# A change to a kernel

A Trainium2 kernel in raw Bass for eight cores. Each change is traced through the code before it is run; then its result is given, and at the end why.

## The inputs

From the reference program:

~~~python
D_MODEL = 1024
BATCH = 1
SEQ = 1024
DEPTH = 1
D_MIX = D_MODEL
CONV_WIDTH = D_MIX // 2
CONV_K = 3
ATTN_HEADS = 8
HEAD_DIM = 64
ATTN_WIDTH = ATTN_HEADS * HEAD_DIM
IDX_HEADS = 8
IDX_DIM = 64
TOPK_MAX = 256
Q_BLOCK = 128
GROUP_DIM = 64
N_GROUPS = D_MIX // GROUP_DIM
NORM_EPS = 1e-6
NEG_INF = -1e30
IN_SPLIT_SIZES = (CONV_WIDTH, CONV_WIDTH, CONV_WIDTH, CONV_WIDTH,
                  ATTN_WIDTH, ATTN_WIDTH, ATTN_WIDTH, ATTN_WIDTH,
                  IDX_HEADS * IDX_DIM, IDX_DIM, IDX_HEADS)
IN_COLS = sum(IN_SPLIT_SIZES)
kernel_name = "hybrid_shortconv_dsa_alibi_adaln"
_drawn_inputs = setup_inputs
def setup_inputs(seed: int = 0) -> dict:
    key = jax.random.key(seed)
    ks = jax.random.split(key, 12)
    f32 = jnp.float32
    x = jax.random.normal(ks[0], (BATCH, SEQ, D_MODEL), f32)
    c = jax.random.normal(ks[1], (BATCH, D_MODEL), f32)
    w_ada = jax.random.normal(ks[2], (DEPTH, D_MODEL, 3 * D_MODEL), f32) * (0.5 * D_MODEL ** -0.5)
    b_ada = jax.random.normal(ks[3], (DEPTH, 3 * D_MODEL), f32) * 0.02
    w_in = jax.random.normal(ks[4], (DEPTH, D_MODEL, IN_COLS), f32) * (D_MODEL ** -0.5)
    conv_w = jax.random.normal(ks[5], (DEPTH, CONV_K, CONV_WIDTH), f32) * (CONV_K ** -0.5)
    conv_b = jax.random.normal(ks[6], (DEPTH, CONV_WIDTH), f32) * 0.02
    idx_k_gain = 1.0 + 0.02 * jax.random.normal(ks[7], (DEPTH, IDX_DIM), f32)
    idx_k_bias = 0.02 * jax.random.normal(ks[8], (DEPTH, IDX_DIM), f32)
    mix_norm_gain = 1.0 + 0.02 * jax.random.normal(ks[9], (DEPTH, D_MIX), f32)
    w_out = jax.random.normal(ks[10], (DEPTH, D_MIX, D_MODEL), f32) * (D_MIX ** -0.5)
    final_gain = 1.0 + 0.02 * jax.random.normal(ks[11], (D_MODEL,), f32)
    return {"x": x, "c": c, "w_ada": w_ada, "b_ada": b_ada, "w_in": w_in,
            "conv_w": conv_w, "conv_b": conv_b, "idx_k_gain": idx_k_gain,
            "idx_k_bias": idx_k_bias, "mix_norm_gain": mix_norm_gain,
            "w_out": w_out, "final_gain": final_gain}
def setup_inputs(seed=0):
    import zlib
    import numpy as np
    out = dict(_drawn_inputs(seed))
    spreads = {}
    factors = {'conv_b': 8.0,
     'idx_k_gain': 4.777,
     'idx_k_bias': 5.523,
     'mix_norm_gain': 8.0,
     'final_gain': 2.824}
    for name, (base, spread) in spreads.items():
        noise = np.random.default_rng([zlib.crc32(name.encode()), seed]).standard_normal(out[name].shape)
        drawn = base * np.exp(spread * noise) if base else spread * noise
        out[name] = __import__('jax').numpy.asarray(drawn.astype(out[name].dtype))
    for name, factor in factors.items():
        out[name] = (out[name] * factor).astype(out[name].dtype)
    return out
~~~

## The kernel

This version passes the check below. Parts that the changes do not touch are left out, as marked.

~~~python
from contextlib import ExitStack
import concourse.bass as bass
from concourse import mybir
CORES = 8
P = 128
S = 1024
DM = 1024
KT = DM // P
NT = S // P
HALF = 512
HD = 64
HEADS = 8
PAIRS = HEADS // 2
GROUPS = HALF // HD
CT = HALF // P
TOPK = min(256, S // 4)
BITS = 31
EPS = 1e-6
NEG = -1e30
SLOPE = [2.0 ** (-8.0 * (i + 1) / HEADS) for i in range(HEADS)]
ATT_SCALE = HD ** -0.5
IDX_SCALE = (HD ** -0.5) * (HEADS ** -0.5)
OWN = S - P
HALO = 2
CW = P + HALO
COL = {"cb": 0, "cc": 512, "cx": 1024, "cz": 1536, "q": 2048, "k": 2560, "v": 3072, "az": 3584, "qi": 4096}
COL_KI = 4608
KIW = HD + HEADS
V_C, V_SCALE, V_SHIFT, V_CW, V_CB, V_GAIN, V_KG, V_KB, V_OWN, V_END = 0, 8, 16, 24, 36, 40, 48, 49, 50, 52
# ... lines 30 to 33 left out
ALU = mybir.AluOpType
ACT = mybir.ActivationFunctionType
SLAB = 1024
SLOTS = 5
STREAM = (["k0", "k1"] + [f"qi{i}" for i in range(4)] + ["k3"]
          + [f"{n}{i}" for n in ("az", "cz", "cb", "q") for i in range(4)] + [f"g{i}" for i in range(KT)]
          + [n for t in range(CT) for n in (f"cc{t}", f"cx{t}")] + [f"wo{i}" for i in range(3)])
APART = [f"wo{i}" for i in range(3, KT)]
PLACE = {n: i for i, n in enumerate(STREAM + APART)}
SPLIT = {n: i for i, n in enumerate(n for n in STREAM if n[0] not in "gw")}
USED = {n: i for i, n in enumerate(["k0", "k1"] + [f"qi{i}" for i in range(4)] + ["k2"] + list(SPLIT)[6:])}
TAKEN = {1: 0, 0: 1, 2: 2, 3: 3}
def build(nc, xt, xo, vecs, w_ki, w_ada, w_v, w_k2, stream, gate_bias, fgain_in, out):
    with ExitStack() as ctx:
        def sb(name, shape, dt, stack=ctx):
            return stack.enter_context(nc.sbuf_tensor(name, shape, dt))
        def ps(name, shape):
            return ctx.enter_context(nc.psum_tensor(name, shape, F32))
        def sem(name):
            return ctx.enter_context(nc.semaphore(name))
        def region(*spec):
            with ExitStack() as st:
                return [sb(name, shape, dt, st) for name, shape, dt in spec]
# ... lines 57 to 61 left out
        k_raw, k_sq, z_k, ki_s, qi2, qi_raw, _, over_first = region(
            ("k_raw", [P, S], F32), ("k_sq", [P, NT, HD], F32), ("z_k", [P, NT, HD], F32), ("ki_s", [P, S], F32R),
            ("qi2", [P, PAIRS, 2, 2, P], F32R), ("qi_raw", [P, S], F32), ("before_over", [P, S], F32),
            ("over_first", [P, S], BF16))
# ... lines 66 to 84 left out
        (r_all,) = region(("r_all", [P, S], F32))
        over, c_b = region(("over", [P, S], BF16), ("c_b", [P, HALF], F32))
# ... lines 87 to 89 left out
        z_gate = sb("z_gate", [P, 2, HALF], F32)
# ... lines 91 to 117 left out
        def row(t, r, width=HALF):
            return t[:, r, 0:width]
        def rows2(t, r):
            return t[:, r:r + 2, 0:HALF]
# ... lines 122 to 131 left out
        ps_p = ps("ps_p", [P, 2, HALF])
        ps_m = ps("ps_m", [P, 2, HALF])
# ... lines 134 to 162 left out
        w_used = sem("w_used")
# ... lines 164 to 188 left out
        rel_added = sem("rel_added")
# ... lines 190 to 192 left out
        z_tanh = sem("z_tanh")
        z_done = sem("z_done")
        cb_copied = sem("cb_copied")
# ... lines 196 to 201 left out
        q_scaled = sem("q_scaled")
# ... lines 203 to 252 left out
        bv_taken = sem("bv_taken")
        bv_spread = sem("bv_spread")
        bv_copied = sem("bv_copied")
        o_shifted = sem("o_shifted")
        block = ctx.enter_context(nc.Block())
        def loaded(name):
            if name in APART:
                return apart_in[APART.index(name)], 16
            i = PLACE[name]
            return w_loaded[i % SLOTS], 16 * (i // SLOTS + 1)
        def part(ring, name, **shape):
            form = "p (k n) -> p k n" if shape else None
            if name == "k2":
                slab = (k2_raw if ring is ring_raw else k2_hi if ring is ring_hi else k2_lo)[:]
            elif name in APART:
                at = APART.index(name)
                if at == 4:
                    return late_a[:, KT - 1, :].rearrange("p (k n) -> p k n", k=2)
                return (late_b[:, 2:4, HALF:S], late_b[:, 4:6, HALF:S], late_b[:, 6:8, HALF:S], late_a[:, 0:2, HALF:S])[at]
            else:
                slab = ring[:, PLACE[name] % SLOTS, :]
            return slab.rearrange(form, **shape) if form else slab
        def in_halves(t):
            return t.rearrange("p (h n) -> p h n", h=2)
        def bank_of_k(c):
            return (in_halves(ps_l[:, 1, :]), ps_p[:], ps_m[:], in_halves(ps_l[:, 1, :]))[c]
        def bank_of_score(i):
            return (ps_p[:], in_halves(ps_l[:, 0, :]), in_halves(ps_l[:, 1, :]))[i % 3]
        def sq_slot(kt):
            return 1 + (kt - 1) % 3 if kt else 0
        def own_tok(kt, a):
            return h_own[:, kt, a, HALO:CW]
        def rows_of(e):
            return slice(e * HD, (e + 1) * HD)
        def cols(half):
            return slice(half * HALF, (half + 1) * HALF)
        def bank_of_v(t):
            return ps_m[:, t, :] if t < 2 else ps_l[:, (t - 2) % 4 // 2, cols(t % 2)]
        def doubled(t):
            return t.rearrange("p (g c n) -> p g c n", c=2, n=HD)
        def ki_parts(a):
            return ps_l[:, 0, :].rearrange("p (t a n) -> p t a n", t=NT, a=2)[:, :, a, :]
        def two_pairs(t, half):
            return t[:, half, :].rearrange("p (g e n) -> p g e n", g=2, e=2)
        def groups(t):
            return t.rearrange("p (g n) -> p g n", n=HD)
        def key_view(c, e, high):
            rows = rows_of(e if high else 1 - e)
            return k_s[rows, 2 * c + e, :].rearrange("p (h n) -> p h n", h=2)
        @block.sync
        def _(sp):
            sp.dma_start(vec[:], vecs).then_inc(vec_in, 16)
            def load_x(kt):
                sp.dma_start(x_in[:, kt, :], xt[:, kt, :]).then_inc(x_loaded[kt], 16)
            def load(name):
                i = PLACE[name]
                if i >= SLOTS:
                    before = STREAM[i - SLOTS]
                    if before in SPLIT:
                        sp.wait_ge(w_used, USED[before] + 1)
                    else:
                        sp.wait_ge(gate_added, int(before[1:]) + 1)
                sp.dma_start(ring_raw[:, i % SLOTS, :], stream[i]).then_inc(w_loaded[i % SLOTS], 16)
            def load_ada(a, kt):
                if a == 1:
                    sp.wait_ge(mod_made, kt + 1)
                sp.dma_start(ada[:, kt, :], w_ada[a, kt]).then_inc(ada_in[kt], 16)
# ... lines 320 to 346 left out
            load("qi2")
            load_ada(1, 6)
            load_ada(1, 7)
            load("qi3")
            load("k3")
            for i in range(4):
                sp.wait_ge(mod_made, KT + i + 1)
                sp.dma_start(wv_raw[:, 2 * i:2 * i + 2, :], w_v[:, 2 * i:2 * i + 2, :]).then_inc(v_in[i], 16)
            for name in STREAM[PLACE["k3"] + 1:]:
                if name == "g0":
                    sp.wait_ge(gate_cleared, 1)
                    sp.dma_start(gate_part[0:1], gate_bias.rearrange("(a h n) -> a h n", a=1, h=2)).then_inc(bias_in, 16)
                if name == "wo0":
                    sp.wait_ge(v_mm, NT)
                    sp.wait_ge(selected, 1)
                    for at, apart in enumerate(APART):
                        sp.dma_start(part(ring_raw, apart), stream[PLACE[apart]].rearrange("p (k n) -> p k n", k=2)
                                     ).then_inc(apart_in[at], 16)
                load(name)
# ... lines 366 to 375 left out
        def _(pool):
            G = nc.gpsimd
            steps = [0]
            def link(ins):
                steps[0] += 1
                ins.then_inc(const_step, 1)
                pool.wait_ge(const_step, steps[0])
# ... lines 383 to 392 left out
            for base in (0, -HD):
                link(G.affine_select(out=centre[:, 0, :], in_=centre[:, 0, :], compare_op=ALU.not_equal, fill=1.0 - 1.0 / HD,
                                     base=base, pattern=[[-1, HD]], channel_multiplier=1))
            def slab_low(name):
                pool.wait_ge(w_high, SPLIT[name] + 1)
                G.tensor_tensor(part(ring_lo, name), part(ring_raw, name), part(ring_hi, name).bitcast(F32),
                                ALU.subtract).then_inc(w_low, 1)
# ... lines 400 to 414 left out
            G.memset(bits[:, BITS:BITS + 1], 0)
            slab_low("k1")
            pool.wait_ge(mod_made, KT + 4)
            for i in range(4):
                slab_low(f"qi{i}")
            pool.wait_ge(k2_high, 1)
            G.tensor_tensor(k2_lo[:], k2_raw[:], k2_hi[:].bitcast(F32), ALU.subtract).then_inc(k2_low, 1)
            slab_low("k3")
            for i in range(4):
                pool.wait_ge(wv_high, i + 1)
                two = slice(2 * i, 2 * i + 2)
                G.tensor_tensor(wv_lo[:, two, :], wv_raw[:, two, :], wv_hi[:, two, :].bitcast(F32),
                                ALU.subtract).then_inc(wv_low, 1)
            for group in ("az", "cz", "cb"):
                for i in range(4):
                    slab_low(f"{group}{i}")
            pool.wait_ge(w_used, USED["k3"] + 1)
            pool.wait_ge(v_mm, NT // 2)
            G.memset(gate_part, 0.0).then_inc(gate_cleared, 1)
            G.iota(neg_dist, pattern=[[HALF, 2], [1, HALF]], base=-OWN, channel_multiplier=-1,
                   allow_small_or_imprecise_dtypes=True).then_inc(dist_made, 1)
            for i in range(4):
                slab_low(f"q{i}")
            pool.wait_ge(bias_in, 16)
            for k in range(KT):
                pool.wait_ge(gate_scaled, k + 1)
                if k > 0:
                    pool.wait_ge(gate_added, k)
                G.tensor_tensor(gate_part, gate_part, part(ring_raw, f"g{k}", k=2, n=HALF), ALU.add).then_inc(gate_added, 1)
            def conv_product(t):
                pool.wait_ge(conv_copied, t + 1)
                G.tensor_tensor(conv_in[:, t % 2, :, 0, :], conv_in[:, t % 2, :, 0, :], conv_in[:, t % 2, :, 1, :],
                                ALU.add).then_inc(conv_added, 1)
                pool.wait_ge(conv_added, t + 1)
                G.tensor_tensor(u[:, t * CW:(t + 1) * CW], conv_in[:, t % 2, 0, 0, :], conv_in[:, t % 2, 1, 0, :],
                                ALU.mult).then_inc(u_made, 1)
                pool.wait_ge(u_made, t + 1)
                before = u[:, t * CW:t * CW + HALO]
                G.tensor_scalar(before, before, own[:, 1:2], 0.0, ALU.mult, ALU.add).then_inc(u_clear, 1)
            def conv_taps(t):
                pool.wait_ge(u_clear, t + 1)
                pool.wait_ge(conv_first, t + 1)
                for j in range(2):
# ... lines 458 to 461 left out
                    G.tensor_scalar(tap_out, u[:, t * CW + j:t * CW + j + P], vec[:, tap:tap + 1], 0.0, ALU.mult,
                                    ALU.add).then_inc(conv_scaled, 1)
                    pool.wait_ge(conv_scaled, n + 1)
                    dst = conv_t[:, t * P:(t + 1) * P]
                    G.tensor_tensor(dst, dst, tap_out, ALU.add).then_inc(conv_tap, 1)
            for name in ("cc0", "cx0", "cc1", "cx1"):
                slab_low(name)
# ... lines 469 to 481 left out
        def _(act):
            A = nc.scalar
            act.wait_ge(vec_in, 16)
            A.activation(silu_c[:, 0, :], vec[:, V_C:V_C + KT], ACT.Tanh, scale=0.5).then_inc(silu_tanh, 1)
            def square(kt):
                act.wait_ge(x_loaded[kt], 16)
                if kt >= 4:
                    act.wait_ge(x_summed, kt - 3)
                A.activation(sq[:, sq_slot(kt), :], x_in[:, kt, :], ACT.Square).then_inc(x_sq, 1)
            def scaled_high(kt):
                act.wait_ge(mod_made, kt + 1)
                A.activation(h_hi[:, kt, :], x_in[:, kt, :], ACT.Copy, scale=mod[:, 0, kt:kt + 1]).then_inc(h_high, 1)
            def slab_high(name):
                act.wait_ge(*loaded(name))
                A.activation(part(ring_hi, name), part(ring_raw, name), ACT.Copy).then_inc(w_high, 1)
# ... lines 497 to 525 left out
            def keys_high(c):
                act.wait_ge(k_scaled, TAKEN[c] + 1)
                for e in range(2):
                    A.activation(key_view(c, e, True), bank_of_k(c)[rows_of(e), :, :], ACT.Copy).then_inc(k_high, 1)
            def own_shifted(kt):
                if kt == 0:
                    act.wait_ge(own_scaled, 1)
                act.wait_ge(mod_made, KT + kt + 1)
                A.activation(h_raw[:, kt, 0, :], h_raw[:, kt, 0, :], ACT.Identity, scale=mod[:, 0, kt:kt + 1],
                             bias=mod[:, 1, kt:kt + 1]).then_inc(own_made, 1)
            def turned_high(dst, src, turned, done):
                for half in range(2):
                    act.wait_ge(turned, half + 1)
                    A.activation(dst[:, 2 * half:2 * half + 2, :, 0, :], two_pairs(src, half), ACT.Copy).then_inc(done, 1)
            def values_weight_high(i):
                act.wait_ge(v_in[i], 16)
                act.wait_ge(mod_made, KT + 4 + i + 1)
                two = slice(2 * i, 2 * i + 2)
                A.activation(wv_hi[:, two, :], wv_raw[:, two, :], ACT.Copy).then_inc(wv_high, 1)
            def own_halves_high(a):
                act.wait_ge(own_made, 4 * a + 4)
                four = slice(4 * a, 4 * a + 4)
                A.activation(h_own[:, four, 1, :], h_raw[:, four, 0, :], ACT.Copy).then_inc(own_high, 1)
            for kt in range(4):
                own_shifted(kt)
            act.wait_ge(k_raw_made, 1)
            A.activation(ps_l[:, 0, :], silu_row[:], ACT.Copy).then_inc(silu_moved, 1)
            slab_high("qi0")
            own_halves_high(0)
# ... lines 555 to 568 left out
            act.wait_ge(ki_var, 1)
            A.activation(root_k[:, 0, :], kvar[:], ACT.Sqrt, scale=1.0 / HD, bias=eps[:, 0:1]).then_inc(ki_root, 1)
            act.wait_ge(w_used, USED["qi3"] + 1)
            A.activation(doubled(qi_raw[:]), groups(ps_p[:, 0, :]).unsqueeze(2).to_broadcast([P, HEADS, 2, HD]),
                         ACT.Copy).then_inc(qi_copied, 1)
            A.activation(shift2[:, :, 0], mod[:, 1, :], ACT.Copy).then_inc(shift_high, 1)
            act.wait_ge(ki_turned, 1)
            for half in range(2):
                A.activation(ki_s[0:HD, cols(half)], ps_l[0:HD, 0, cols(half)], ACT.Identity,
                             bias=vec[0:HD, V_KB:V_KB + 1]).then_inc(ki_high, 1)
            turned_high(qi2, ps_p, qi_turned, qi_high)
            slab_high("k3")
            for i in range(HEADS):
                act.wait_ge(scored, i + 1)
                A.activation(bank_of_score(i), bank_of_score(i), ACT.Relu).then_inc(relu_done, 1)
                if i == 0:
                    values_weight_high(0)
                if i == 3:
                    values_weight_high(1)
                if i == 5:
                    values_weight_high(2)
            values_weight_high(3)
            keys_high(2)
            for i in range(4):
                slab_high(f"az{i}")
            def value_high(t):
                act.wait_ge(v_mm, t + 1)
                if t == 0:
                    act.wait_ge(rel_added, HEADS)
                A.activation(v_s[:, t, :, 0:HD], groups(bank_of_v(t)), ACT.Copy, scale=root[:, 1, t:t + 1]).then_inc(v_high, 1)
            def gate_tanh(j, last):
                act.wait_ge(w_used, USED[last] + 1)
                A.activation(z_gate[:, j, :], ps_m[:, j, :], ACT.Tanh, scale=0.5).then_inc(z_tanh, 1)
            def gate_slab(k):
                act.wait_ge(*loaded(f"g{k}"))
                A.activation(part(ring_raw, f"g{k}"), part(ring_raw, f"g{k}"), ACT.Copy,
                             scale=silu_c[:, 2, k:k + 1]).then_inc(gate_scaled, 1)
            slab_high("cz0")
            keys_high(3)
            value_high(0)
            value_high(1)
            slab_high("cz1")
            slab_high("cz2")
            gate_tanh(0, "az3")
            slab_high("cz3")
            slab_high("cb0")
            value_high(2)
            slab_high("cb1")
            slab_high("cb2")
            gate_tanh(1, "cz3")
            slab_high("cb3")
            slab_high("q0")
            value_high(3)
            slab_high("q1")
            slab_high("q2")
            act.wait_ge(w_used, USED["cb3"] + 1)
            A.activation(c_b[:], ps_p[:, 0, :], ACT.Copy).then_inc(cb_copied, 1)
            slab_high("q3")
            value_high(4)
            for k in range(KT - 3):
                gate_slab(k)
            value_high(5)
            for k in range(KT - 3, KT):
                gate_slab(k)
            slab_high("cc0")
            slab_high("cx0")
            slab_high("cc1")
            value_high(6)
            act.wait_ge(bv_summed, 1)
            A.activation(b_v2[0:2, :], ps_p[0:2, 0, :], ACT.Copy).then_inc(bv_taken, 1)
            slab_high("cx1")
            slab_high("cc2")
            value_high(7)
            turned_high(q2, ps_m, q_turned, q_high)
            act.wait_ge(bv_spread, 1)
            A.activation(b_v, ps_p[:, 1, :], ACT.Copy).then_inc(bv_copied, 1)
            def softmax_exp(h):
                act.wait_ge(masked, h + 1)
                A.activation(logit[:, h % 2, :], logit[:, h % 2, :], ACT.Exp, scale=-1.0, bias=neg_max[:, h:h + 1],
                             accum_out=w_sum[:, h:h + 1]).then_inc(exp_done, 1)
            def conv_copy(t):
                act.wait_ge(w_used, USED[f"cx{t}"] + 1)
                if t >= 2:
                    act.wait_ge(u_made, t - 1)
                src = ps_p[:, :, 0:2 * CW]
                A.activation(conv_in[:, t % 2].rearrange("p a c n -> p a (c n)"), src, ACT.Copy).then_inc(conv_copied, 1)
            conv_copy(0)
            slab_high("cx2")
# ... lines 657 to 659 left out
            def turned_p_high(h):
                for half in range(2):
                    act.wait_ge(p_turned, 2 * h + half + 1)
                    if h >= 2:
                        act.wait_ge(pv_done, h - 1)
                    A.activation(pt[:, h % 2, 0, cols(half)], ps_l[:, 1, cols(half)], ACT.Copy).then_inc(pt_high, 1)
            def mixed(n, first, last, bank):
                act.wait_ge(y_turned, n + 1)
                for kt in range(first, last):
                    A.activation(yt[:, kt, :], bank[:, (kt - first) * P:(kt - first + 1) * P], ACT.Copy,
                                 scale=half_gain[:, kt:kt + 1]).then_inc(y_ready, 1)
            def attention_root(pr):
                act.wait_ge(var_done, 2 * (pr + 1) + (1 if pr >= 2 else 0))
                for h in (2 * pr, 2 * pr + 1):
                    last = A.activation(rs[:, 0, 1, h:h + 1], var[:, 1, h:h + 1], ACT.Sqrt, scale=1.0 / HD,
                                        bias=tiny[:, h:h + 1])
                last.then_inc(rs_root, 1)
            def conv_started(t):
                act.wait_ge(u_made, t + 1)
                A.activation(conv_t[:, t * P:(t + 1) * P], u[:, t * CW + 2:t * CW + 2 + P], ACT.Identity,
                             scale=vec[:, V_CW + 2 * CT + t:V_CW + 2 * CT + t + 1],
                             bias=vec[:, V_CB + t:V_CB + t + 1]).then_inc(conv_first, 1)
# ... lines 682 to 710 left out
        def _(dve):
            V = nc.vector
            steps = [0]
            def link(ins):
                steps[0] += 1
                ins.then_inc(dve_step, 1)
                dve.wait_ge(dve_step, steps[0])
# ... lines 718 to 723 left out
            def modulate(a, kt, silu):
                dve.wait_ge(ada_in[kt], 16 * (a + 1))
                V.tensor_tensor_reduce(ada[:, kt, :], ada[:, kt, :], silu, 1.0,
                                       vec[:, (V_SCALE, V_SHIFT)[a] + kt:(V_SCALE, V_SHIFT)[a] + kt + 1],
                                       ALU.mult, ALU.add, mod[:, a, kt:kt + 1]).then_inc(mod_made, 1)
            def sum_square(kt):
                dve.wait_ge(x_sq, kt + 1)
                if kt > 1:
                    dve.wait_ge(x_summed, kt - 1)
                V.tensor_tensor(sq[:, 0, :], sq[:, 0, :], sq[:, sq_slot(kt), :], ALU.add).then_inc(x_summed, 1)
            def scaled_low(kt):
                dve.wait_ge(h_high, kt + 1)
                V.scalar_tensor_tensor(h_lo[:, kt, :], x_in[:, kt, :], mod[:, 0, kt:kt + 1], h_hi[:, kt, :].bitcast(F32),
                                       ALU.mult, ALU.subtract).then_inc(h_low, 1)
# ... lines 738 to 758 left out
            def keys_scaled(c):
                dve.wait_ge(w_used, USED[f"k{c}"] + 1)
                V.tensor_tensor(bank_of_k(c), bank_of_k(c), in_halves(r_all[:]), ALU.mult).then_inc(k_scaled, 1)
            def keys_low(c):
                for e in range(2):
                    dve.wait_ge(k_high, 2 * TAKEN[c] + e + 1)
                    V.tensor_tensor(key_view(c, e, False), bank_of_k(c)[rows_of(e), :, :],
                                    key_view(c, e, True).bitcast(F32), ALU.subtract).then_inc(k_low, 1)
            def turned_low(dst, src, high, done):
                for half in range(2):
                    dve.wait_ge(high, half + 1)
                    two = slice(2 * half, 2 * half + 2)
                    V.tensor_tensor(dst[:, two, :, 1, :], two_pairs(src, half), dst[:, two, :, 0, :].bitcast(F32),
                                    ALU.subtract).then_inc(done, 1)
            def shift(kt, silu=silu_row[:]):
                modulate(1, kt, silu)
            def own_halves_low(a):
                dve.wait_ge(own_high, a + 1)
                four = slice(4 * a, 4 * a + 4)
                V.tensor_tensor(h_own[:, four, 0, :], h_raw[:, four, 0, :], h_own[:, four, 1, :].bitcast(F32),
                                ALU.subtract).then_inc(own_low, 1)
# ... lines 780 to 786 left out
            V.tensor_tensor(h_raw[:, :, 0, :], x_in[:, :, OWN - HALO:S],
                            r_all[:, OWN - HALO:S].unsqueeze(1).to_broadcast([P, KT, CW]), ALU.mult).then_inc(own_scaled, 1)
            dve.wait_ge(ki_mm, 1)
            dve.wait_ge(own_scaled, 1)
# ... lines 791 to 804 left out
            dve.wait_ge(ki_sq, 1)
            V.tensor_reduce(kvar[:], k_sq[:], axis=mybir.AxisListType.X, op=ALU.add).then_inc(ki_var, 1)
            dve.wait_ge(ki_root, 1)
            link(V.reciprocal(root_k[:, 1, :], root_k[:, 0, :]))
# ... lines 809 to 812 left out
            V.tensor_reduce(w_idx[:], w_parts[:].rearrange("p (c h) -> p h c", c=2), axis=mybir.AxisListType.X,
                            op=ALU.add).then_inc(wi_taken, 1)
            for half in range(2):
                dve.wait_ge(ki_high, half + 1)
                V.scalar_tensor_tensor(ki_s[HD:P, cols(half)], ps_l[0:HD, 0, cols(half)], vec[0:HD, V_KB:V_KB + 1],
                                       ki_s[0:HD, cols(half)].bitcast(F32), ALU.add, ALU.subtract).then_inc(ki_low, 1)
            turned_low(qi2, ps_p, qi_high, qi_low)
            dve.wait_ge(wi_taken, 1)
            dve.wait_ge(const_done, 1)
            dve.wait_ge(qi_low, 2)
            for i in range(HEADS):
                dve.wait_ge(relu_done, i + 1)
                if i > 0:
                    dve.wait_ge(rel_added, i)
                V.scalar_tensor_tensor(in_halves(score[:]), bank_of_score(i), w_idx[:, i:i + 1], in_halves(score[:]),
                                       ALU.mult, ALU.add).then_inc(rel_added, 1)
                if i == 5:
                    keys_scaled(2)
            dve.wait_ge(rel_added, HEADS)
            def value_low(t):
                dve.wait_ge(v_high, t + 1)
                V.scalar_tensor_tensor(v_s[:, t, :, HD:P], groups(bank_of_v(t)), root[:, 1, t:t + 1],
                                       v_s[:, t, :, 0:HD].bitcast(F32), ALU.mult, ALU.subtract).then_inc(v_low, 1)
            def gate_z(j):
                dve.wait_ge(z_tanh, j + 1)
                V.scalar_tensor_tensor(z_gate[:, j, :], z_gate[:, j, :], 1.0, ps_m[:, j, :], ALU.add,
                                       ALU.mult).then_inc(z_done, 1)
            def queries_scaled():
                dve.wait_ge(w_used, USED["q3"] + 1)
                for half in range(2):
                    four = slice(4 * half, 4 * half + 4)
                    V.tensor_tensor(doubled(q_raw[:, half, :]),
                                    groups(ps_p[:, 1, :])[:, four, :].unsqueeze(2).to_broadcast([P, 4, 2, HD]),
                                    head_scale[:, four].unsqueeze(2).unsqueeze(3).to_broadcast([P, 4, 2, HD]),
                                    ALU.mult).then_inc(q_scaled, 1)
            link(V.memset(cand[:], 0))
            def bisect(i):
                junk = over_first if i <= 2 else over
                link(V.tensor_scalar(junk[:], score[:], cand[:, 0:1].bitcast(F32), 0.0, ALU.is_ge, ALU.add,
                                     accum_out=cnt[:, 0:1]))
                lost = -1.0 if i == 0 else float(1 << (BITS - i))
                link(V.tensor_scalar(miss[:], cnt[:, 0:1], float(TOPK), lost, ALU.is_lt, ALU.mult))
                link(V.tensor_scalar(cand[:], cand[:], miss[:, 0:1], bits[:, i:i + 1], ALU.bitwise_xor, ALU.bitwise_xor))
            def shift_parted():
                dve.wait_ge(shift_high, 1)
                V.tensor_tensor(shift2[:, :, 1], mod[:, 1, :], shift2[:, :, 0].bitcast(F32), ALU.subtract).then_inc(shift_low, 1)
            between = {0: [(keys_low, 2)], 1: [(keys_scaled, 3)], 2: [(keys_low, 3)], 3: [(value_low, 0)], 5: [(value_low, 1)],
                       7: [(shift_parted,)], 8: [(gate_z, 0)], 10: [(value_low, 2)], 13: [(gate_z, 1)], 15: [(value_low, 3)],
                       21: [(value_low, 4)], 23: [(queries_scaled,)], 26: [(value_low, 5)]}
            for i in range(BITS + 1):
                bisect(i)
                for step, *of in between.get(i, []):
                    step(*of)
            dve.wait_ge(dist_made, 1)
            link(V.tensor_scalar(level[:], cand[:, 0:1].bitcast(F32), NEG / 2, None, ALU.max))
            link(V.tensor_scalar(rank, score2, level[:, 0:1], 0.0, ALU.is_gt, ALU.add, accum_out=cnt[:, 0:1]))
            link(V.tensor_scalar(cnt[:, 1:2], cnt[:, 0:1], -1.0, float(TOPK), ALU.mult, ALU.add))
            link(V.tensor_scalar(equal, score2, level[:, 0:1], None, ALU.is_equal))
# ... lines 871 to 874 left out
            link(V.scalar_tensor_tensor(rank, score2, level[:, 0:1], equal, ALU.is_le, ALU.subtract))
            V.scalar_tensor_tensor(score2, rank, NEG, neg_dist, ALU.mult, ALU.add).then_inc(selected, 1)
            dve.wait_ge(selected, 1)
            def conv_gate():
                dve.wait_ge(conv_turned, 1)
                dve.wait_ge(cb_copied, 1)
                link(V.tensor_tensor(y_c, ps_p[:, 1, :], c_b[:], ALU.mult))
                link(V.tensor_tensor(y_sq, y_c, y_c, ALU.mult))
                V.tensor_reduce(var[:, 0, :], groups(y_sq), axis=mybir.AxisListType.X, op=ALU.add).then_inc(var_done, 1)
            def conv_norm():
                dve.wait_ge(rs_root, 1)
                link(V.reciprocal(rs[:, 1, 0, :], rs[:, 0, 0, :]))
                link(V.tensor_tensor(groups(y_c), groups(y_c), rs[:, 1, 0, :].unsqueeze(2).to_broadcast([P, GROUPS, HD]),
                                     ALU.mult))
                dve.wait_ge(z_done, 2)
                V.tensor_tensor(y_c, y_c, z_gate[:, 1, :], ALU.mult).then_inc(y_made, 1)
            def mask(h):
                dve.wait_ge(logits_done, h + 1)
                if h >= 2:
                    dve.wait_ge(p_turned, 2 * h - 2)
                V.tensor_tensor_reduce(logit[:, h % 2, :], ps_l[:, 0, :], score[:], -SLOPE[h], 3e38, ALU.add, ALU.min,
                                       neg_max[:, h:h + 1]).then_inc(masked, 1)
            def turned_p_low(h):
                for half in range(2):
                    dve.wait_ge(pt_high, 2 * h + half + 1)
                    V.tensor_tensor(pt[:, h % 2, 1, cols(half)], ps_l[:, 1, cols(half)],
                                    pt[:, h % 2, 0, cols(half)].bitcast(F32), ALU.subtract).then_inc(pt_low, 1)
            def sum_out(pr):
# ... lines 903 to 907 left out
                dst = groups(o_raw)[:, 2 * pr:2 * pr + 2, :]
                V.tensor_reduce(dst, src, axis=mybir.AxisListType.X, op=ALU.add).then_inc(o_taken, 1)
                dve.wait_ge(o_taken, pr + 1)
                dve.wait_ge(bv_copied, 1)
                for h in (2 * pr, 2 * pr + 1):
                    at = slice(h * HD, (h + 1) * HD)
                    V.scalar_tensor_tensor(o_raw[:, at], b_v[:, at], w_sum[:, h:h + 1], o_raw[:, at], ALU.mult,
                                           ALU.add).then_inc(o_shifted, 1)
                for h in (2 * pr, 2 * pr + 1):
                    at = slice(h * HD, (h + 1) * HD)
# ... lines 918 to 920 left out
            def normalise(pr):
                dve.wait_ge(rs_root, pr + 2)
                two = slice(2 * pr, 2 * pr + 2)
                link(V.reciprocal(rs[:, 1, 1, two], rs[:, 0, 1, two]))
                for h in (2 * pr, 2 * pr + 1):
                    at = slice(h * HD, (h + 1) * HD)
                    V.scalar_tensor_tensor(y_a[:, at], o_raw[:, at], rs[:, 1, 1, h:h + 1], z_gate[:, 0, at], ALU.mult,
                                           ALU.mult).then_inc(y_made, 1)
# ... lines 929 to 968 left out
        def _(pe):
            T = nc.tensor
# ... lines 971 to 976 left out
            def keys(c, kt, half, parts=(0, 1)):
                hi, lo = (part(r, f"k{c}", k=KT, n=P)[:, kt, :] for r in (ring_hi, ring_lo))
                dst = bank_of_k(c)[:, half, :]
                if 0 in parts:
                    T.matmul(dst, hi, h_hi[:, kt, cols(half)], start=(kt == 0), stop=False)
                    ins = T.matmul(dst, hi, h_lo[:, kt, cols(half)], start=False, stop=False)
                if 1 in parts:
                    ins = T.matmul(dst, lo, h_hi[:, kt, cols(half)], start=False, stop=(kt == KT - 1))
                return ins
            def index_key(kt):
                if kt == 0:
                    pe.wait_ge(ki_w_low, 1)
                pe.wait_ge(h_low, kt + 1)
                for half in range(2):
                    dst = ps_l[:, 0, cols(half)]
                    T.matmul(dst, wki_cat[:, kt, :], h_hi[:, kt, cols(half)], start=(kt == 0), stop=False)
                    last = T.matmul(dst, wki_cat[:, kt, :], h_lo[:, kt, cols(half)], start=False, stop=(kt == KT - 1))
                if kt == KT - 1:
                    last.then_inc(ki_mm, 1)
            def first_keys(c, kt):
                if kt == 0:
                    pe.wait_ge(w_low, SPLIT[f"k{c}"] + 1)
                    if c == 1:
                        pe.wait_ge(centre_done, 1)
                for half in range(2):
                    last = keys(c, kt, half)
                if kt == KT - 1:
                    last.then_inc(w_used, 1)
# ... lines 1005 to 1026 left out
            def keys_half(c, half, first=0, last=KT):
                for kt in range(first, last):
                    ins = keys(c, kt, half)
                if half == 1 and last == KT:
                    ins.then_inc(w_used, 1)
            def project_slab(group, i, dst):
                name = f"{group}{i}"
                pe.wait_ge(w_low, SPLIT[name] + 1)
                hi, lo = (part(r, name, k=2, n=HALF) for r in (ring_hi, ring_lo))
                for j in range(2):
                    kt = 2 * i + j
                    T.matmul(dst, own_tok(kt, 1), hi[:, j, :], start=(kt == 0), stop=False)
                    T.matmul(dst, own_tok(kt, 1), lo[:, j, :], start=False, stop=False)
                    last = T.matmul(dst, own_tok(kt, 0), hi[:, j, :], start=False, stop=(kt == KT - 1))
                last.then_inc(w_used, 1)
            def project(group, dst):
                for i in range(4):
                    project_slab(group, i, dst)
            def turn(dst, src, n=4):
                for t in range(n):
                    last = T.transpose(dst[:, t * P:(t + 1) * P], src[:, t * P:(t + 1) * P], ident[:])
                return last
            def turn_heads(bank, src, half, done):
                for h in range(4):
                    last = T.transpose(bank[:, half, h * P:(h + 1) * P], src[:, half, h * P:(h + 1) * P], ident[:])
                last.then_inc(done, 1)
            def keys_parts(c, half, which, first=0, last=KT):
                for kt in range(first, last):
                    ins = keys(c, kt, half, (which,))
                return ins
# ... lines 1057 to 1095 left out
            keys_parts(2, 0, 1, 0, 6)
            def value_passes(t):
                if t == 0:
                    pe.wait_ge(wv_low, 4)
                    pe.wait_ge(k_low, 6)
                elif t == 2:
                    pe.wait_ge(rel_added, HEADS)
                elif t == 4:
                    pe.wait_ge(k_low, HEADS)
                elif t >= 6:
                    pe.wait_ge(v_low, t - 3)
                tok, dst = slice(t * P, (t + 1) * P), bank_of_v(t)
                for i in range(3 * KT):
                    kt, (h, w) = i // 3, ((h_hi, wv_hi), (h_hi, wv_lo), (h_lo, wv_hi))[i % 3]
                    ins = T.matmul(dst, h[:, kt, tok], w[:, kt, :], start=(i == 0), stop=(i == 3 * KT - 1))
                ins.then_inc(v_mm, 1)
            pe.wait_ge(qi_low, 2)
            for i in range(HEADS):
                if i == 2:
                    pe.wait_ge(k_low, 4)
                if i >= 3:
                    pe.wait_ge(rel_added, i - 2)
                for half in range(2):
                    if i == 0:
# ... lines 1120 to 1125 left out
                    keys_parts(2, 0, 1, 6, KT)
                elif i == 1:
                    keys_parts(2, 1, 1, 0, 3)
                elif i == 2:
                    keys_parts(2, 1, 1, 3, KT).then_inc(w_used, 1)
            pe.wait_ge(rel_added, 6)
            pe.wait_ge(w_low, SPLIT["k3"] + 1)
            keys_half(3, 0)
            keys_half(3, 1)
            value_passes(0)
            value_passes(1)
            pe.wait_ge(v_low, 1)
            project("az", ps_m[:, 0, :])
            value_passes(2)
            pe.wait_ge(v_low, 2)
            project("cz", ps_m[:, 1, :])
            value_passes(3)
            pe.wait_ge(rel_added, HEADS)
            project("cb", ps_p[:, 0, :])
            value_passes(4)
            project("q", ps_p[:, 1, :])
            value_passes(5)
            value_passes(6)
            pe.wait_ge(shift_low, 1)
            pe.wait_ge(cb_copied, 1)
            for kt in range(KT):
                T.matmul(ps_p[0:2, 0, :], shift2[:, kt, :], wv_hi[:, kt, :], start=(kt == 0), stop=False)
                last = T.matmul(ps_p[0:2, 0, :], shift2[:, kt, :], wv_lo[:, kt, :], start=False, stop=(kt == KT - 1))
            last.then_inc(bv_summed, 1)
            value_passes(7)
            pe.wait_ge(q_scaled, 2)
            pe.wait_ge(bv_taken, 1)
            T.matmul(ps_p[:, 1, :], ones[0:2, 0:1].to_broadcast([2, P]), b_v2[0:2, :], start=True, stop=True).then_inc(bv_spread, 1)
            pe.wait_ge(z_done, 2)
            for half in range(2):
                turn_heads(ps_m, q_raw, half, q_turned)
            def logits(h):
                if h == 0:
                    pe.wait_ge(q_low, 2)
                    pe.wait_ge(k_low, HEADS)
                    pe.wait_ge(v_low, NT)
                else:
                    pe.wait_ge(masked, h)
                for half in range(2):
                    dst = ps_l[:, 0, cols(half)]
                    T.matmul(dst, q2[:, h // 2, h % 2, 0, :], k_s[:, h, cols(half)], start=True, stop=False)
                    last = T.matmul(dst, q2[:, h // 2, h % 2, 1, :], k_s[:, h, cols(half)], start=False, stop=True)
                last.then_inc(logits_done, 1)
            def conv_slab(t, a):
                name = (f"cc{t}", f"cx{t}")[a]
                if t == 0:
                    pe.wait_ge(bv_copied, 1)
                else:
                    pe.wait_ge(conv_copied, t)
                pe.wait_ge(w_low, SPLIT[name] + 1)
                hi, lo = (part(r, name, k=KT, n=P) for r in (ring_hi, ring_lo))
                dst = ps_p[:, a, 0:2 * CW]
                for kt in range(KT):
                    T.matmul(dst, hi[:, kt, :], h_own[:, kt].rearrange("p a n -> p (a n)"), start=(kt == 0), stop=False)
                    last = T.matmul(dst[:, 0:CW], lo[:, kt, :], h_own[:, kt, 1, :], start=False, stop=(kt == KT - 1))
                last.then_inc(w_used, 1)
            conv_slab(0, 0)
            conv_slab(0, 1)
# ... lines 1189 to 1192 left out
            def turn_p(h):
                pe.wait_ge(exp_done, h + 1)
                for half in range(2):
                    if h >= 1:
                        pe.wait_ge(pt_low, 2 * h - 1 + half)
                    turn(ps_l[:, 1, cols(half)], logit[:, h % 2, cols(half)]).then_inc(p_turned, 1)
# ... lines 1199 to 1213 left out
            def project_out(kt, halves=(0, 1)):
                pe.wait_ge(*loaded(f"wo{kt}"))
                pe.wait_ge(y_ready, kt + 1)
                slab = part(ring_raw, f"wo{kt}", k=2, n=HALF)
                for half in halves:
                    last = T.matmul(ps_p[:, half, :], yt[:, kt, :], slab[:, half, :], start=(kt == 0), stop=(kt == KT - 1))
                    if kt == KT - 1:
                        last.then_inc(out_mm, 1)
# ... lines 1222 to 1260 left out
def kernel(x, c, w_ada, b_ada, w_in, conv_w, conv_b, idx_k_gain, idx_k_bias, mix_norm_gain, w_out, final_gain):
# ... lines 1262 to 1264 left out
    def tiles(w):
        return w.reshape(KT, P, -1).transpose(1, 0, 2)
    def columns(v):
        return np.asarray(v).reshape(-1, P).T
# ... lines 1269 to 1272 left out
        group, i = name.rstrip("0123456789"), int(name[-1])
# ... lines 1274 to 1277 left out
        elif group in ("k", "cc", "cx"):
# ... lines 1279 to 1306 left out
    ins = {n: nc.dram_tensor(n, a.shape, F32, kind="ExternalInput").ap() for n, a in maps[0].items()}
    out = nc.dram_tensor("out", (P, DM), F32, kind="ExternalOutput").ap()
# ... lines 1309 to 1313 left out
~~~

## The check

Each version is built for the chip and then run in the instruction-level simulator with its race detector on. The run must end, and the outputs must be finite and agree with the reference within bounds. A version can fail by a data race, a semaphore race, a deadlock, NaN or inf, wrong values, a read of memory that it has not written, or a refusal by the build. The simulator fills memory that was never written with NaN and refuses most reads of bytes that still belong to an earlier tile. The race detector takes semaphore waits and drains, with what follows from them, as order. Queue order serves between TensorE's matmuls and transposes, except in the row-tile case below; on another engine it does not order a compute instruction's write after an earlier compute instruction's read, whatever the distance. It also counts as data races, when nothing orders them, two engines on one PSUM bank and 32-partition quadrant, reads included; two matmuls from different row tiles of one tiling mode into one bank and quadrant; and two Pool instructions in which different Q7 cores both read or both write the same 16 partitions, the cores being counted from each operand's start partition. A wait on an engine's compute instruction covers its earlier compute instructions. Most reads of SBUF or PSUM bytes last written under another tensor's name are refused, padding included.

## Change 1, to the kernel above

~~~diff
--- before.py
+++ after.py
@@ -421,11 +421,13 @@
             G.tensor_tensor(k2_lo[:], k2_raw[:], k2_hi[:].bitcast(F32), ALU.subtract).then_inc(k2_low, 1)
             slab_low("k3")
             for i in range(4):
+                slab_low(f"az{i}")
+            for i in range(4):
                 pool.wait_ge(wv_high, i + 1)
                 two = slice(2 * i, 2 * i + 2)
                 G.tensor_tensor(wv_lo[:, two, :], wv_raw[:, two, :], wv_hi[:, two, :].bitcast(F32),
                                 ALU.subtract).then_inc(wv_low, 1)
-            for group in ("az", "cz", "cb"):
+            for group in ("cz", "cb", "q"):
                 for i in range(4):
                     slab_low(f"{group}{i}")
             pool.wait_ge(w_used, USED["k3"] + 1)
@@ -433,8 +435,6 @@
             G.memset(gate_part, 0.0).then_inc(gate_cleared, 1)
             G.iota(neg_dist, pattern=[[HALF, 2], [1, HALF]], base=-OWN, channel_multiplier=-1,
                    allow_small_or_imprecise_dtypes=True).then_inc(dist_made, 1)
-            for i in range(4):
-                slab_low(f"q{i}")
             pool.wait_ge(bias_in, 16)
             for k in range(KT):
                 pool.wait_ge(gate_scaled, k + 1)
@@ -581,16 +581,12 @@
             for i in range(HEADS):
                 act.wait_ge(scored, i + 1)
                 A.activation(bank_of_score(i), bank_of_score(i), ACT.Relu).then_inc(relu_done, 1)
-                if i == 0:
-                    values_weight_high(0)
-                if i == 3:
-                    values_weight_high(1)
-                if i == 5:
-                    values_weight_high(2)
-            values_weight_high(3)
+                if i in (0, 3, 5):
+                    slab_high(f"az{(0, 3, 5).index(i)}")
             keys_high(2)
+            slab_high("az3")
             for i in range(4):
-                slab_high(f"az{i}")
+                values_weight_high(i)
             def value_high(t):
                 act.wait_ge(v_mm, t + 1)
                 if t == 0:
@@ -598,42 +594,46 @@
                 A.activation(v_s[:, t, :, 0:HD], groups(bank_of_v(t)), ACT.Copy, scale=root[:, 1, t:t + 1]).then_inc(v_high, 1)
             def gate_tanh(j, last):
                 act.wait_ge(w_used, USED[last] + 1)
-                A.activation(z_gate[:, j, :], ps_m[:, j, :], ACT.Tanh, scale=0.5).then_inc(z_tanh, 1)
+                A.activation(z_gate[:, j, :], ps_p[:, j, :], ACT.Tanh, scale=0.5).then_inc(z_tanh, 1)
             def gate_slab(k):
                 act.wait_ge(*loaded(f"g{k}"))
                 A.activation(part(ring_raw, f"g{k}"), part(ring_raw, f"g{k}"), ACT.Copy,
                              scale=silu_c[:, 2, k:k + 1]).then_inc(gate_scaled, 1)
+            keys_high(3)
+            gate_tanh(0, "az3")
             slab_high("cz0")
-            keys_high(3)
+            slab_high("cz1")
             value_high(0)
-            value_high(1)
-            slab_high("cz1")
             slab_high("cz2")
-            gate_tanh(0, "az3")
             slab_high("cz3")
             slab_high("cb0")
-            value_high(2)
+            value_high(1)
+            gate_tanh(1, "cz3")
             slab_high("cb1")
             slab_high("cb2")
-            gate_tanh(1, "cz3")
             slab_high("cb3")
+            value_high(2)
             slab_high("q0")
-            value_high(3)
+            act.wait_ge(w_used, USED["cb3"] + 1)
+            A.activation(c_b[:], ps_m[:, 0, :], ACT.Copy).then_inc(cb_copied, 1)
             slab_high("q1")
             slab_high("q2")
-            act.wait_ge(w_used, USED["cb3"] + 1)
-            A.activation(c_b[:], ps_p[:, 0, :], ACT.Copy).then_inc(cb_copied, 1)
             slab_high("q3")
+            value_high(3)
+            for k in range(2):
+                gate_slab(k)
             value_high(4)
-            for k in range(KT - 3):
+            for k in range(2, 4):
                 gate_slab(k)
             value_high(5)
-            for k in range(KT - 3, KT):
+            for k in range(4, 6):
+                gate_slab(k)
+            value_high(6)
+            for k in range(6, KT):
                 gate_slab(k)
             slab_high("cc0")
             slab_high("cx0")
             slab_high("cc1")
-            value_high(6)
             act.wait_ge(bv_summed, 1)
             A.activation(b_v2[0:2, :], ps_p[0:2, 0, :], ACT.Copy).then_inc(bv_taken, 1)
             slab_high("cx1")
@@ -835,14 +835,14 @@
                                        v_s[:, t, :, 0:HD].bitcast(F32), ALU.mult, ALU.subtract).then_inc(v_low, 1)
             def gate_z(j):
                 dve.wait_ge(z_tanh, j + 1)
-                V.scalar_tensor_tensor(z_gate[:, j, :], z_gate[:, j, :], 1.0, ps_m[:, j, :], ALU.add,
+                V.scalar_tensor_tensor(z_gate[:, j, :], z_gate[:, j, :], 1.0, ps_p[:, j, :], ALU.add,
                                        ALU.mult).then_inc(z_done, 1)
             def queries_scaled():
                 dve.wait_ge(w_used, USED["q3"] + 1)
                 for half in range(2):
                     four = slice(4 * half, 4 * half + 4)
                     V.tensor_tensor(doubled(q_raw[:, half, :]),
-                                    groups(ps_p[:, 1, :])[:, four, :].unsqueeze(2).to_broadcast([P, 4, 2, HD]),
+                                    groups(ps_m[:, 1, :])[:, four, :].unsqueeze(2).to_broadcast([P, 4, 2, HD]),
                                     head_scale[:, four].unsqueeze(2).unsqueeze(3).to_broadcast([P, 4, 2, HD]),
                                     ALU.mult).then_inc(q_scaled, 1)
             link(V.memset(cand[:], 0))
@@ -856,9 +856,9 @@
             def shift_parted():
                 dve.wait_ge(shift_high, 1)
                 V.tensor_tensor(shift2[:, :, 1], mod[:, 1, :], shift2[:, :, 0].bitcast(F32), ALU.subtract).then_inc(shift_low, 1)
-            between = {0: [(keys_low, 2)], 1: [(keys_scaled, 3)], 2: [(keys_low, 3)], 3: [(value_low, 0)], 5: [(value_low, 1)],
-                       7: [(shift_parted,)], 8: [(gate_z, 0)], 10: [(value_low, 2)], 13: [(gate_z, 1)], 15: [(value_low, 3)],
-                       21: [(value_low, 4)], 23: [(queries_scaled,)], 26: [(value_low, 5)]}
+            between = {0: [(keys_low, 2)], 3: [(shift_parted,)], 5: [(keys_scaled, 3)], 7: [(keys_low, 3)], 9: [(gate_z, 0)],
+                       11: [(value_low, 0)], 14: [(value_low, 1)], 16: [(gate_z, 1)], 18: [(value_low, 2)],
+                       24: [(value_low, 3)], 26: [(queries_scaled,)], 29: [(value_low, 4)], 31: [(value_low, 5)]}
             for i in range(BITS + 1):
                 bisect(i)
                 for step, *of in between.get(i, []):
@@ -1132,31 +1132,31 @@
             pe.wait_ge(w_low, SPLIT["k3"] + 1)
             keys_half(3, 0)
             keys_half(3, 1)
+            pe.wait_ge(rel_added, 7)
+            project("az", ps_p[:, 0, :])
             value_passes(0)
             value_passes(1)
+            project("cz", ps_p[:, 1, :])
+            value_passes(2)
             pe.wait_ge(v_low, 1)
-            project("az", ps_m[:, 0, :])
-            value_passes(2)
+            project("cb", ps_m[:, 0, :])
+            value_passes(3)
             pe.wait_ge(v_low, 2)
-            project("cz", ps_m[:, 1, :])
-            value_passes(3)
-            pe.wait_ge(rel_added, HEADS)
-            project("cb", ps_p[:, 0, :])
-            value_passes(4)
-            project("q", ps_p[:, 1, :])
-            value_passes(5)
-            value_passes(6)
+            project("q", ps_m[:, 1, :])
+            for t in range(4, 7):
+                value_passes(t)
+            pe.wait_ge(z_done, 1)
             pe.wait_ge(shift_low, 1)
-            pe.wait_ge(cb_copied, 1)
             for kt in range(KT):
                 T.matmul(ps_p[0:2, 0, :], shift2[:, kt, :], wv_hi[:, kt, :], start=(kt == 0), stop=False)
                 last = T.matmul(ps_p[0:2, 0, :], shift2[:, kt, :], wv_lo[:, kt, :], start=False, stop=(kt == KT - 1))
             last.then_inc(bv_summed, 1)
             value_passes(7)
-            pe.wait_ge(q_scaled, 2)
+            pe.wait_ge(z_done, 2)
             pe.wait_ge(bv_taken, 1)
             T.matmul(ps_p[:, 1, :], ones[0:2, 0:1].to_broadcast([2, P]), b_v2[0:2, :], start=True, stop=True).then_inc(bv_spread, 1)
-            pe.wait_ge(z_done, 2)
+            pe.wait_ge(cb_copied, 1)
+            pe.wait_ge(q_scaled, 2)
             for half in range(2):
                 turn_heads(ps_m, q_raw, half, q_turned)
             def logits(h):
~~~

### Trace

1. The hunks, in order.
   - Pool: `slab_low("az…")` moves before the `wv_lo` loop, and q moves before `gate_part`/`neg_dist`. Semaphores w_low, wv_low, gate_cleared, dist_made.
   - ACT scoring loop: az0 to az2 replace the `values_weight_high` calls; az3 and the four `wv_hi` writes follow `keys_high(2)`.
   - ACT after it: `gate_tanh` reads `ps_p[:, j]`, `c_b` is copied from `ps_m[:, 0]`, and value_high, slab_high and gate_slab are re-interleaved.
   - DVE: `gate_z` reads ps_p, `queries_scaled` reads `ps_m[:, 1]`.
   - DVE `between`: `keys_scaled(3)` goes from step 1 to 5, `keys_low(3)` from 2 to 7, shift_parted from 7 to 3, and the value_low and gate_z steps move later.
   - PE: az and cz project into ps_p, cb and q into ps_m, with waits rel_added 7, v_low 1 and 2, z_done 1 and 2, cb_copied and q_scaled rearranged.

2. Does Pool still count w_low in SPLIT order? SPLIT is k3=6, az 7–10, cz 11–14, cb 15–18, q 19–22. Pool runs k3, az, (wv), cz, cb, q. ACT's slab_high order is k3, az0, az1, az2, az3, cz, cb, q. PE's w_used order k3 (USED 7), az 8–11, cz 12–15, cb 16–19, q 20–23 also holds. The counts agree.

3. Can the early az high parts block ACT? az0 has PLACE 7, slot 2, and its load waits on qi0 (`w_used` 3). az3 has PLACE 10, slot 0, and waits on qi3 (`w_used` 6). Those uses precede scoring: ACT already waits `w_used, USED["qi3"] + 1` before `qi_copied`. SP loads az after the wv DMAs, which wait on mod_made 9 to 12. Pool itself waits for mod_made 12 ahead of the qi low parts, which precede scoring. No cycle appears here.

4. PSUM for az and cz. Scores use ps_p at i = 0, 3, 6. `pe.wait_ge(rel_added, 7)` follows DVE's read of score 6, so bank `ps_p[:, 0]` is free for az and `ps_p[:, 1]` for cz. `gate_tanh(0, "az3")` waits w_used 12, and `gate_z(0)` waits z_tanh 1. The later bias matmul into `ps_p[0:2, 0]` waits z_done 1, and the one into `ps_p[:, 1]` waits z_done 2. These banks are ordered.

5. PSUM for values, cb and q. v0 and v1 go to ps_m after k_low 6, that is after `keys_low(2)` has read `ps_m`. cb into `ps_m[:, 0]` follows v_low 1, q into `ps_m[:, 1]` follows v_low 2. v2 and v3 use `ps_l[:, 0]` after rel_added 8; v4 and v5 use `ps_l[:, 1]` after k_low 8; v6 waits v_low 3 and v7 v_low 4. The turns into ps_m wait cb_copied 1 and q_scaled 2. Closed by those waits.

6. Is there a deadlock in the new order? PE's az needs only w_low 11 and rel_added 7. v0 needs wv_low 4, and ACT makes wv_hi right after az3. ACT's `keys_high(3)` needs k_scaled 4, from DVE at step 5 once w_used reaches 8. cz2 and cz3 come after value_high(0), but v0 precedes cz on PE. `gate_tanh(1, "cz3")` precedes cb1, while cb0 needs only az3's slot. The c_b copy waits for cb3 (`w_used` 20), which needs v_low 1, given at DVE step 11. q1's load needs only cb0 used. Step 31 exists, as `range(BITS + 1)` ends at 31. v6 and v7 need value_low(2) and (3), at steps 18 and 24. Nothing closes a cycle in the printed lines.

7. What does moving `keys_scaled(3)` to step 5 read? Its instruction is `V.tensor_tensor(bank_of_k(c), bank_of_k(c), in_halves(r_all[:]), ALU.mult)`. r_all is allocated by `(r_all,) = region(("r_all", [P, S], F32))`, 4096 bytes per partition. `region` opens its own `ExitStack` and returns after leaving it, so the space is freed. The next line is `over, c_b = region(("over", [P, S], BF16), ("c_b", [P, HALF], F32))`: 2048 + 2048 = 4096 bytes, at the same start. So over covers r_all bytes 0–2047 (columns 0–511), and c_b covers bytes 2048–4095 (columns 512–1023).

8. Who writes over before step 5? `junk = over_first if i <= 2 else over`, and `V.tensor_scalar(junk[:], score[:], …)` writes all 1024 bf16 values. By hand:
   - i = 0: writes over_first; then keys_low(2).
   - i = 1 and 2: write over_first; no key step runs now. Formerly keys_scaled(3) and keys_low(3) ran here.
   - i = 3: writes over, replacing r_all columns 0–511; then shift_parted.
   - i = 4: writes over again.
   - i = 5: writes over; then keys_scaled(3) reads all of r_all.
   The threshold `i <= 2` is untouched by the diff.

9. Could something rewrite r_all between steps 3 and 5? The only DVE instructions there are the printed bisect ones and `shift_parted`, which writes shift2. A rewrite on another engine would have to be in unseen lines. The order is definite: each bisect write goes through `link`, which waits on dve_step, so the writes of over are complete before the read. It is therefore not a race but an ordered read of foreign bytes. Key tile 3 (heads 6 and 7) would be scaled by pairs of bf16 zeros and ones over its first 512 positions; the check refuses the read first, as those bytes were last written under over's name.

10. Is c_b's half safe? c_b is written after w_used 20, which needs v_low 1 at DVE step 11, after step 5. That half is still r_all's when read.

11. A second consequence of the same move: bisect(6) writes over right after keys_scaled(3)'s read, with no wait on k_scaled or on k_high until `keys_low(3)` at step 7. The Trainium skill's VectorE page says its per-op DRAIN does not make a same-engine read-after-write safe; queue order is likewise not counted by the check for a write after a read. That is a possible race, but it comes one instruction after the refused read.

12. Remaining places: Pool's `gate_part` memset still waits w_used 8 and v_mm 4, and now also follows q's low parts, whose loads precede g0 on SP, so gate_cleared is still reached. dist_made is waited on only after the 32 bisect steps. `z_gate[:, j]` is written by ACT and then by DVE under z_tanh. No further fault shows.

13. Weighing: PSUM moves and counts hold up. The fault in steps 7 to 9 is met on every schedule, since program order and `link` place bisect(3) to (5) before keys_scaled(3). The possible race in step 11 follows it. The forecast is a refused read of r_all bytes that now belong to over.

Verdict before the run: it reads memory that it has not written, or goes out of bounds (chance of passing: 4 in 100).

### Result

The version read memory that it had not written, or went out of bounds.

~~~text
RuntimeError: Attempt to read data for sbuf tensor r_all (id: 47) accessed memory that's potentially conflicting with
  - over (line 49, 
~~~

## Trying a fix

Steps 7 to 9 found this: the refused tensor `r_all` is what `keys_scaled(3)` reads at step 5, and `over` took its bytes at `bisect(3)`. Keeping `over_first` through `bisect(7)` also closes step 11, since `keys_low(3)` then waits before `over` is written.

~~~diff
--- before.py
+++ after.py
@@ -848,5 +848,5 @@
             link(V.memset(cand[:], 0))
             def bisect(i):
-                junk = over_first if i <= 2 else over
+                junk = over_first if i <= 7 else over
                 link(V.tensor_scalar(junk[:], score[:], cand[:, 0:1].bitcast(F32), 0.0, ALU.is_ge, ALU.add,
                                      accum_out=cnt[:, 0:1]))
~~~

`over` is now first written by `bisect(8)`, after `keys_low(3)` has waited for `k_high` 8, which follows `k_scaled` 4 and so the read of `r_all`. No count, allocation or schedule step changes. The risk is a later tenant of `over_first`: its offset, 28672 bytes, would likely be value tile 7, written only after `v_low` 4 at step 24. That layout is in left-out lines, and a hidden second fault in the moved work remains possible. Chance of passing: 80 in 100.

The patched version passed the check.

The run confirms that the `junk` line was the fault that stopped the version; the patched version was not run on a chip. The patch cures it and keeps the whole change. It adds no wait and gives up only earlier use of `over`. `i <= 6` would do by the code: the linked waits of bisect(6) cover the read. The forecast's value tile 7 is a guess at left-out lines, which the pass does not prove.

## Why change 1 failed

The check refuses most reads of bytes last written under another tensor's name, this one included, and `region` closes its `ExitStack` before the tensors it returns are used. Before the change the key step ran at step 1, when only `over_first` had been written; the unchanged threshold protected the read only as long as it stayed ahead of bisect(3).

A chip would be harmed too: by the code's aliasing, heads 6 and 7 would be scaled over positions 0–511 by bf16 comparison bits. That was not run on a chip.

The trace in hindsight. Steps 7 to 9 decided it and hold. Step 9 left open an unseen rewrite of `r_all`; the message settles that the bytes were in conflict with `over`.

By the check's rule on queue order, step 11's possible race would be a second fault of the failing version, but the run stopped at the refused read and did not report it. The patched version lacks it: bisect(6) and (7) write `over_first`, and both their linked waits on `dve_step` and the `k_high` waits of `keys_low(3)` come between the read and the first write of `over` in bisect(8).

The patched version keeps the PSUM moves of steps 4 and 5, so its pass supports them in the simulator. Step 6 rested on the printed lines only; the patch leaves every wait and queue position as it was, so the pass also bears out that the new order closes no cycle.

To carry over. When a read is moved later among loop steps, check whether its buffer came from a scope already closed, which later tensors occupy those bytes, and whether the loop index that switches scratch buffers still lies after the moved read, with a wait that covers the read before the first write of the other buffer.
